# Two-layer block: delta-rule recurrence, then forgetting attention, each with gated feed-forward

A Trainium2 kernel in raw Bass, and a series of changes to it. Each change is traced through the code, then its result is given.

The kernel runs a prompt of 512 tokens and eight streams of 16 tokens through a recurrent layer and an attention layer, each followed by a gated feed-forward in two parts. The sync engine streams weight chunks into two slots of `raw`; the scalar engine copies each into `w_hi`, and the vector engine puts the rounding remainder into `w_lo`, so that `three` can form a product from three matmuls. PSUM banks are planned ahead with `take`, and the counters `bank_filled` and `bank_read` order the tensor engine against the engines that empty the banks. Small two-slot buffers such as `gate_e`, `gate_h`, `split_f`, `past_k` and `past_v` pass data between engines, each guarded by counting semaphores. The residual lives in `h`, which is scaled at the end and stored to `dst["y"]` tile by tile.

## The inputs

The reference program's inputs, by name, type and shape:

~~~text
x_prompt: float32 [1, 512, 1024]
x_sample: float32 [8, 16, 1024]
state_shift: float32 [1, 8, 1024]
state_wkv: float32 [1, 8, 16, 64, 64]
cache_k: float32 [8, 256, 16, 64]
cache_v: float32 [8, 256, 16, 64]
cache_logf: float32 [8, 256, 16]
ln1_g: float32 [2, 1024]
ln2_g: float32 [2, 1024]
w_gate: float32 [2, 1024, 2816]
w_up: float32 [2, 1024, 2816]
w_down: float32 [2, 2816, 1024]
mu: float32 [1, 6, 1024]
w_r: float32 [1, 1024, 1024]
w_k: float32 [1, 1024, 1024]
w_v: float32 [1, 1024, 1024]
w_o: float32 [1, 1024, 1024]
w0: float32 [1, 1024]
w1: float32 [1, 1024, 64]
w2: float32 [1, 64, 1024]
a0: float32 [1, 1024]
a1: float32 [1, 1024, 64]
a2: float32 [1, 64, 1024]
g1: float32 [1, 1024, 128]
g2: float32 [1, 128, 1024]
k_k: float32 [1, 1024]
k_a: float32 [1, 1024]
r_k: float32 [1, 16, 64]
lnx_g: float32 [1, 1024]
lnx_b: float32 [1, 1024]
kv_g: float32 [1024]
w_kvf: float32 [1024, 2064]
b_f: float32 [16]
w_q: float32 [1, 1024, 1024]
w_ob: float32 [1, 1024, 1024]
final_g: float32 [1024]
~~~

## The kernel

This version passes the check below. Parts that the changes do not touch are left out, as marked.

~~~python
import numpy as np
D = 1024
P = 128
NF = D // P
TP = 512
NS = 8
TS = 16
T = TP + NS * TS
HALF = T // 2
NT = T // P
NPT = TP // P
HD = 64
NH = D // HD
PAST = 256
FF = 2816
FFT = (12, 10)
CW = 256
EXT = TP + 1 + NS * (TS + 1)
LEVELS = (2, 4, 8, 16, 32, 64)
SAMPLE_LEVELS = 3
TABLE = {}
_at = 0
# ... lines 23 to 28 left out
TABLE_W = _at
VECTORS = ("ln1_0", "ln1_1", "ln2_0", "ln2_1", "mu0", "mu1", "mu2", "mu3", "mu4", "mu5", "w0", "a0", "k_k", "k_a",
           "r_k", "kv_g", "final_g", "lnx_g", "lnx_b")
NV = len(VECTORS)
def tables():
    t = np.zeros((P, TABLE_W), np.float32)
    def put(name, a):
        lo, hi = TABLE[name]
        t[:, lo:hi] = a
    row, col = np.arange(P)[:, None], np.arange(P)[None, :]
    put("ident", row == col)
    put("ones", 1.0)
    put("head_ones", row // HD == col // HD)
    put("strict_p", row < col)
    put("incl_p", row <= col)
    put("strict_s", (row < col) & (row // TS == col // TS))
    put("incl_s", (row <= col) & (row // TS == col // TS))
    put("pair", (row % 2 == 0) & (col == row + 1))
    lv = np.zeros((P, len(LEVELS), P // 2))
    for n, m in enumerate(LEVELS):
# ... lines 49 to 54 left out
    put("keep", keep[None, :])
    put("causal", np.where(col <= row, 0.0, -1e30))
    put("stream", row // TS == np.arange(NS)[None, :])
    put("head", row // HD == np.arange(2)[None, :])
# ... lines 59 to 67 left out
def sample_mask():
    m = np.full((P, NS, P), -1e30, np.float32)
    for q in range(TS):
        for s in range(NS):
            m[q::TS, s, s * TS:s * TS + q + 1] = 0.0
    return m.reshape(P, NS * P)
# ... lines 74 to 78 left out
    def ffn(layer):
        out, at = [], 0
        for part, tiles in enumerate(FFT):
            for n in range(tiles // 2):
                out += [(f"w_gate{layer}", at + n, full), (f"w_up{layer}", at + n, full)]
            at += tiles // 2
            out += [(f"w_down{layer}{part}", n, tiles // 2 * CW) for n in range(2 * D // CW)]
        return out
# ... lines 87 to 90 left out
def build(nc, src, dst):
# ... lines 92 to 94 left out
    ALU, ACT, AX = mybir.AluOpType, mybir.ActivationFunctionType, mybir.AxisListType
    MUL, ADD, SUB, MAX = ALU.mult, ALU.add, ALU.subtract, ALU.max
    GAMMA = float(np.exp(-0.5))
    start = 16512
    class Space:
        def __init__(self, at, end):
            self.at, self.end = at, end
        def __call__(self, name, shape, dt=F32, rows=P):
            size = 4 * int(np.prod(shape))
            assert self.at + size <= self.end, (name, self.at + size - self.end)
            t = nc.alloc_sbuf_tensor_at(name, [rows, *shape], dt, offset=self.at)
            self.at += (size + 31) // 32 * 32
            return t
# ... lines 108 to 135 left out
    squares = work("squares", [2, T])
    rms_inv = work("rms_inv", [T])
    rms_tmp = work("rms_tmp", [T])
    split_f = work("split_f", [2, T])
    gate_e = work("gate_e", [2, HALF])
    gate_h = work("gate_h", [2, HALF])
# ... lines 142 to 186 left out
    past = Space(rkv_end, arena_at)
    past_k = past("past_k", [2, NF, PAST])
    past_v = past("past_v", [2, PAST // P, D])
    logf = Space(work_at + 4 * 6 * T, rings_at)("logf", [T], rows=2 * NH)
    log_e = Space(work_at, rings_at)("log_e", [T], rows=2 * NH)
# ... lines 192 to 211 left out
    ps = nc.alloc_psum_tensor("ps", [P, 8, 512], F32)
    def tab(name, rows=P):
        lo, hi = TABLE[name]
        return table[0:rows, lo:hi]
    def col(name, k):
        n = VECTORS.index(name)
        return vec[:, n, k:k + 1]
    ident = tab("ident")
    def pair_of(bank, rows=P, n=HALF):
        return ps[0:rows, bank:bank + 2, 0:n]
    def halves(ap):
        return ap.rearrange("p (b n) -> p b n", b=2)
    semaphores = {}
    def S(name):
        if name not in semaphores:
            semaphores[name] = nc.alloc_semaphore(name)
        return semaphores[name]
    bank_filled = [nc.alloc_semaphore(f"bank{b}_filled") for b in range(8)]
    bank_read = [nc.alloc_semaphore(f"bank{b}_read") for b in range(8)]
    uses, owner, place = [0] * 8, [None] * 8, {}
    def take(key, bank, width=1):
        waits = sorted({owner[b] for b in range(bank, bank + width) if owner[b] is not None})
        place[key] = (bank, uses[bank], waits)
        uses[bank] += 1
        for b in range(bank, bank + width):
            owner[b] = (bank, uses[bank])
    def claim(pe, key):
        for bank, n in place[key][2]:
            pe.wait_ge(bank_read[bank], n)
        return place[key][0]
    def fill(mm, key):
        mm.then_inc(bank_filled[place[key][0]], 1)
    def filled(eng, key):
        bank, n, _ = place[key]
        eng.wait_ge(bank_filled[bank], n + 1)
        return bank
    def read(ins, key):
        ins.then_inc(bank_read[place[key][0]], 1)
    def emptied(eng, key):
        bank, n, _ = place[key]
        eng.wait_ge(bank_read[bank], n + 1)
    def emptied_at(*key):
        bank, n, _ = place[key]
        return bank_read[bank], n + 1
    def filled_at(*key):
        bank, n, _ = place[key]
        return bank_filled[bank], n + 1
# ... lines 259 to 262 left out
    C_R, C_K, C_V, C_O = (first_of[w] for w in ("w_r", "w_k", "w_v", "w_o"))
    C_KV, C_F, C_Q, C_OB = (first_of[w] for w in ("w_kv", "w_f", "w_q", "w_ob"))
    C_GU = [[first_of[f"w_gate{l}"], first_of[f"w_gate{l}"] + FFT[0] + 2 * D // CW] for l in (0, 1)]
    C_DN = [[first_of[f"w_down{l}{p}"] for p in (0, 1)] for l in (0, 1)]
    def lin_plan(c, n=4):
        for q in range(n):
            take(("lin", c, q), (c % 2) * 4 + q)
    MIXES = (("w", 1), ("a", 4), ("g", 5), ("r", 0), ("k", 2), ("v", 3))
    SAMPLE = NT - 1
    def ffn_plan(l):
        take(("rms", 1 + 2 * l), 6, 2)
        for part, tiles in enumerate(FFT):
            for n in range(tiles):
                lin_plan(C_GU[l][part] + n)
            for mc in range(D // CW):
                for q in range(4):
                    take(("down", l, part, mc, q), (mc % 2) * 4 + q)
# ... lines 280 to 327 left out
    ITEMS = [("s", s, half) for s in range(NS) for half in range(2)] + [("p", hd, n) for hd in range(NH) for n in range(NPT)]
    NI, NSI = len(ITEMS), 2 * NS
    def out_key(i):
        return ("out", i) if i < NSI else ("out_p", ITEMS[i][1] // 2)
    def ends_tile(i):
        return i >= NSI and (i - NSI) % (2 * NPT) == 2 * NPT - 1
# ... lines 334 to 345 left out
    USERS = ["w", "a", "g", "r", "k", "v", "o", "ffn0", "kv", "q", "ob", "ffn1"]
    use = {n: i for i, n in enumerate(USERS)}
    class Chain:
        def __init__(self, eng, name):
            self.eng, self.sem, self.n = eng, S(name), 0
        def mark(self, ins):
            ins.then_inc(self.sem, 1)
            self.n += 1
        def wait(self):
            self.eng.wait_ge(self.sem, self.n)
        def __call__(self, ins):
            self.mark(ins)
            self.wait()
    def load_chunk(sp, c):
        w, i, n = stream[c]
        if c >= 2:
            sp.wait_ge(S("w_lo_made"), c - 1)
        sp.dma_start(raw[:, c % 2, 0:n], src[w][i]).then_inc(S(f"raw{c % 2}_in"), 16)
    chunk_end = {0: filled_at("low", 2)}
    for c in list(range(C_R, C_V)) + list(range(C_O, C_O + 4)) + list(range(C_KV, C_KV + 4)) \
            + list(range(C_Q, C_Q + 4)) + list(range(C_OB, C_OB + 4)):
        chunk_end[c] = filled_at("lin", c, 3)
    for c in list(range(C_V, C_O)) + list(range(C_KV + 4, C_KV + 8)):
        chunk_end[c] = filled_at("lin", c, 2)
    chunk_end[C_F] = filled_at("f")
    for l in (0, 1):
        for part, tiles in enumerate(FFT):
            for n in range(tiles):
                chunk_end[C_GU[l][part] + n] = filled_at("lin", C_GU[l][part] + n, 3)
            for mc in range(D // CW):
                c = C_DN[l][part] + 2 * mc
# ... lines 377 to 382 left out
    def wait_chunk_used(eng, c):
        eng.wait_ge(*chunk_end[c])
    def make_hi(act, c):
        n = stream[c][2]
        act.wait_ge(S(f"raw{c % 2}_in"), 16 * (c // 2 + 1))
        if c >= 2:
            wait_chunk_used(act, c - 2)
        act.activation(w_hi[:, c % 2, 0:n], raw[:, c % 2, 0:n], ACT.Copy).then_inc(S("w_hi_made"), 1)
    def make_lo(dve, c):
        n = stream[c][2]
        dve.wait_ge(S("w_hi_made"), c + 1)
        dve.tensor_tensor(w_lo[:, c % 2, 0:n], raw[:, c % 2, 0:n], w_hi[:, c % 2, 0:n].bitcast(F32), SUB) \
           .then_inc(S("w_lo_made"), 1)
    def three(pe, out, w, wl, x, xl, start, stop):
        pe.matmul(out, w, x, start=start, stop=False)
        pe.matmul(out, w, xl, start=False, stop=False)
        return pe.matmul(out, wl, x, start=False, stop=stop)
    def chunk_views(c, tiles=NF, width=CW):
        n = tiles * width
        return (w_hi[:, c % 2, 0:n].rearrange("p (k n) -> p k n", k=tiles),
                w_lo[:, c % 2, 0:n].rearrange("p (k n) -> p k n", k=tiles))
    def wait_split(pe, user, k):
        pe.wait_ge(S("x_lo_made"), 8 * use[user] + k + 1)
    def pe_features(pe, c, user):
        pe.wait_ge(S("w_lo_made"), c + 1)
        hi, lo = chunk_views(c)
        for q in range(4):
            mt, t0 = q // 2, q % 2 * HALF
            bank = claim(pe, ("lin", c, q))
            for k in range(NF):
                if q == 0:
                    wait_split(pe, user, k)
                mm = three(pe, ps[:, bank, 0:HALF], hi[:, k, mt * P:(mt + 1) * P], lo[:, k, mt * P:(mt + 1) * P],
                           x_hi[:, k, t0:t0 + HALF], x_lo[:, k, t0:t0 + HALF], k == 0, k == NF - 1)
            fill(mm, ("lin", c, q))
    def pe_tokens(pe, c, user):
        pe.wait_ge(S("w_lo_made"), c + 1)
        hi, lo = chunk_views(c)
        for q in range(3):
            bank = claim(pe, ("lin", c, q))
            for t in range(2 * q, min(2 * q + 2, NT)):
                out = ps[:, bank, t % 2 * CW:(t % 2 + 1) * CW]
                for k in range(NF):
# ... lines 426 to 430 left out
                    mm = pe.matmul(out, xl, hi[:, k, :], start=False, stop=k == NF - 1)
            fill(mm, ("lin", c, q))
    def pe_pair(pe, key, c, width, user, m0=0):
        pe.wait_ge(S("w_lo_made"), c + 1)
        hi, lo = chunk_views(c, NF, width)
        bank = claim(pe, key)
        for b in range(2):
            for k in range(NF):
                wait_split(pe, user, k)
                t0 = b * HALF
                mm = three(pe, ps[:, bank + b, 0:HALF], hi[:, k, m0:m0 + P], lo[:, k, m0:m0 + P],
                           x_hi[:, k, t0:t0 + HALF], x_lo[:, k, t0:t0 + HALF], k == 0, k == NF - 1)
        fill(mm, key)
    def act_x_hi(act, user, k, source, source_made):
        act.wait_ge(*source_made)
        if use[user]:
            act.wait_ge(*user_end[USERS[use[user] - 1]])
        act.activation(x_hi[:, k, :], source, ACT.Copy).then_inc(S("x_hi_made"), 1)
    def dve_x_lo(dve, user, k, source):
        dve.wait_ge(S("x_hi_made"), 8 * use[user] + k + 1)
        dve.tensor_tensor(x_lo[:, k, :], source, x_hi[:, k, :].bitcast(F32), SUB).then_inc(S("x_lo_made"), 1)
    def added_key(j, m, half):
        if j in (1, 3):
            return ("lin", (C_O if j == 1 else C_OB) + m // 2, m % 2 * 2 + half)
        return ("down", j // 2 - 1, 1, m // 2, m % 2 * 2 + half)
    def act_rms(act, j, chain, sq, inv, tmp):
# ... lines 457 to 470 left out
    def pe_rms(pe, j, sq):
        bank = claim(pe, ("rms", j))
        for k in range(NF):
            pe.wait_ge(S("squared"), 8 * j + k + 1)
            for b in range(2):
                mm = pe.matmul(ps[:, bank + b, 0:HALF], tab("ones"), sq[:, k % 2, b * HALF:(b + 1) * HALF],
                               start=k == 0, stop=k == NF - 1)
            if k < NF - 1:
                mm.then_inc(S("summed"), 1)
        fill(mm, ("rms", j))
    def dve_rms(dve, j, chain, inv, tmp, tmp2):
        bank = filled(dve, ("rms", j))
        read(dve.tensor_scalar(halves(tmp[:, :]), pair_of(bank), 1.0 / D, 1e-5, MUL, ADD), ("rms", j))
        dve.wait_ge(S("root_made"), j + 1)
        chain(dve.tensor_tensor(tmp2, inv[:, :], inv[:, :], MUL))
        chain(dve.tensor_tensor(tmp2, tmp2, tmp[:, :], MUL))
        chain(dve.tensor_scalar(tmp2, tmp2, -0.5, 1.5, MUL, ADD))
        chain(dve.tensor_tensor(inv[:, :], inv[:, :], tmp2, MUL))
    NORM_USERS = ["ffn0", "kv", "q", "ffn1"]
    def source_event(user, k):
        return S("x_scaled"), 8 * NORM_USERS.index(user) + k + 1
    def dve_norm_split(dve, user, gain, before_lo=None):
        for k in range(NF + 1):
            if k < NF:
                if k >= 2:
                    dve.wait_ge(S("x_lo_made"), 8 * use[user] + k - 1)
                dve.scalar_tensor_tensor(split_f[:, k % 2, :], h[:, k, :], col(gain, k), rms_inv[:, :], MUL, MUL) \
                   .then_inc(S("x_scaled"), 1)
            if k:
                dve_x_lo(dve, user, k - 1, split_f[:, (k - 1) % 2, :])
    def act_norm_split(act, user):
        for k in range(NF):
            act_x_hi(act, user, k, split_f[:, k % 2, :], source_event(user, k))
    HID0 = [[0, 2 * FFT[0]], [2 * (FFT[0] + FFT[1]), 2 * (2 * FFT[0] + FFT[1])]]
    def pe_ffn(pe, l):
        for part, tiles in enumerate(FFT):
# ... lines 507 to 509 left out
            for mc in range(D // CW):
                for kc in range(2):
# ... lines 512 to 514 left out
                    for q in range(4):
# ... lines 516 to 518 left out
                        for k in range(kt):
                            kk_ = kc * kt + k
                            pe.wait_ge(S("hid_lo_made"), HID0[l][part] + 2 * kk_ + 2)
                            mm = three(pe, ps[:, bank, 0:HALF],
                                       hi[:, k, mt * P:(mt + 1) * P], lo[:, k, mt * P:(mt + 1) * P],
                                       hid_hi[:, kk_, t0:t0 + HALF], hid_lo[:, kk_, t0:t0 + HALF],
                                       kc == 0 and k == 0, kc == 1 and k == kt - 1)
                        if kc == 1:
                            fill(mm, key)
                        elif q == 3:
                            mm.then_inc(S("down_first_half"), 1)
    def act_ffn(act, l):
        for part, tiles in enumerate(FFT):
            for pair in range(tiles // 2):
                cg = C_GU[l][part] + 2 * pair
                make_hi(act, cg + 1)
                make_hi(act, cg + 2)
                for q in range(5):
                    n = HID0[l][part] + 4 * pair + q
                    if q < 4:
                        bank = filled(act, ("lin", cg, q))
                        if q >= 2:
                            emptied(act, ("lin", cg + 1, q - 2))
                        elif pair:
                            emptied(act, ("lin", cg - 1, q + 2))
                        act.activation(gate_e[:, q % 2, :], ps[:, bank, 0:HALF], ACT.Exp, scale=-1.0) \
                           .then_inc(S("gate_exp"), 1)
                    if q:
                        emptied(act, ("lin", cg + 1, q - 1))
                        if part or l:
                            act.wait_ge(*chunk_end[C_GU[l][part] - 1])
                        p = q - 1
                        t0 = p % 2 * HALF
                        act.activation(hid_hi[:, 2 * pair + p // 2, t0:t0 + HALF], gate_h[:, p % 2, :], ACT.Copy) \
                           .then_inc(S("hid_hi_made"), 1)
            for mc in range(D // CW):
                for kc in range(2):
                    c = C_DN[l][part] + 2 * mc + kc
                    if c + 1 < len(stream):
                        make_hi(act, c + 1)
    def dve_ffn(dve, l, chain):
        for part, tiles in enumerate(FFT):
            for pair in range(tiles // 2):
                cg = C_GU[l][part] + 2 * pair
                make_lo(dve, cg + 1)
                make_lo(dve, cg + 2)
                for q in range(5):
                    n = HID0[l][part] + 4 * pair + q
                    if q < 4:
                        e = gate_e[:, q % 2, :]
                        dve.wait_ge(S("gate_exp"), n + 1)
                        chain(dve.tensor_scalar(e, e, 1.0, None, ADD))
                        chain(dve.reciprocal(e, e))
                        read(dve.tensor_tensor(e, ps[:, place[("lin", cg, q)][0], 0:HALF], e, MUL), ("lin", cg, q))
                        emptied(dve, ("lin", cg, q))
                        bank = filled(dve, ("lin", cg + 1, q))
                        if n >= 2:
                            dve.wait_ge(S("hid_lo_made"), n - 1)
                        read(dve.tensor_tensor(gate_h[:, q % 2, :], ps[:, bank, 0:HALF], e, MUL), ("lin", cg + 1, q))
                    if q:
                        dve.wait_ge(S("hid_hi_made"), n)
                        p = q - 1
                        t0 = p % 2 * HALF
                        j = 2 * pair + p // 2
                        dve.tensor_tensor(hid_lo[:, j, t0:t0 + HALF], gate_h[:, p % 2, :],
                                          hid_hi[:, j, t0:t0 + HALF].bitcast(F32), SUB).then_inc(S("hid_lo_made"), 1)
            for mc in range(D // CW):
                for kc in range(2):
                    c = C_DN[l][part] + 2 * mc + kc
                    if c + 1 < len(stream):
                        make_lo(dve, c + 1)
                for q in range(4):
                    key = ("down", l, part, mc, q)
                    before = ("down", l, 0, mc, q) if part else ("lin", (C_OB if l else C_O) + mc, q)
                    add_to_h(dve, key, before, 2 * mc + q // 2, q % 2 * HALF)
    def add_to_h(dve, key, before, m, t0):
        bank = filled(dve, key)
        if before:
            emptied(dve, before)
        read(dve.tensor_tensor(h[:, m, t0:t0 + HALF], h[:, m, t0:t0 + HALF], ps[:, bank, 0:HALF], ADD), key)
    def tokens(ap, prompt, lead):
        if prompt:
            return ap[:, lead:lead + TP]
        return ap[:, TP + 1:EXT].rearrange("p (s t) -> p s t", s=NS)[:, :, lead:lead + TS]
    def plain(ap, prompt):
        return ap[:, 0:TP] if prompt else ap[:, TP:T].rearrange("p (s t) -> p s t", s=NS)
    def act_first(act, chain):
        make_hi(act, 0)
        act.wait_ge(S("shift_tab_in"), 16)
        act.activation(xn[:, :, TP + 1:EXT].rearrange("p k (s t) -> p k s t", s=NS)[:, :, :, 0], shift_tab[:, :, :],
                       ACT.Copy).then_inc(S("before_made"), 1)
        act_rms(act, 0, chain, squares0, rms_inv0, rms_tmp0)
        act.wait_ge(S("normed"), NF)
        act.activation(shift_out[:, :, :], xn[:, :, TP:EXT:TS + 1], ACT.Copy).then_inc(S("shift_out_made"), 1)
    def act_low(act, m):
        key = ("low", m)
        bank = filled(act, key)
        if m == 0:
            read(act.activation(halves(low_wa[0:64, :]), pair_of(bank)[0:64], ACT.Tanh), key)
        elif m == 1:
            read(act.activation(halves(low_wa[64:P, :]), pair_of(bank)[64:P], ACT.Copy), key)
        else:
            read(act.activation(halves(low_g[:, :]), pair_of(bank), ACT.Exp, scale=-1.0), key)
# ... lines 622 to 633 left out
    def dve_first(dve, chain):
# ... lines 635 to 641 left out
        for k in range(NF):
            for prompt in (True, False):
                ins = dve.scalar_tensor_tensor(tokens(xn[:, k, :], prompt, 1), plain(h[:, k, :], prompt),
                                               col("ln1_0", k), plain(rms_inv0[:, :], prompt), MUL, MUL)
            ins.then_inc(S("normed"), 1)
        dve.wait_ge(S("normed"), NF)
        for mi, (user, mu) in enumerate(MIXES):
            for k in range(NF + 1):
                e = 8 * mi + k
                if k < NF:
# ... lines 652 to 654 left out
                    for prompt in (True, False):
                        ins = dve.scalar_tensor_tensor(plain(mix_f[:, e % 2, :], prompt), plain(mix_x[:, e % 2, :], prompt),
                                                       col(f"mu{mu}", k), tokens(xn[:, k, :], prompt, 1), MUL, ADD)
                    ins.then_inc(S("mixed"), 1)
                if k:
# ... lines 660 to 687 left out
    def act_feature_groups(act, c, n, dst_t):
        for q in range(4):
            bank = filled(act, ("lin", c, q))
            read(act.activation(dst_t[:, 2 * n + q // 2, q % 2 * HALF:(q % 2 + 1) * HALF], ps[:, bank, 0:HALF], ACT.Copy),
                 ("lin", c, q))
    def act_token_groups(act, c, n):
        for q in range(3):
            bank = filled(act, ("lin", c, q))
            nt = min(2, NT - 2 * q)
            read(act.activation(v_tok[:, 2 * q:2 * q + nt, n * CW:(n + 1) * CW],
                                ps[:, bank, 0:nt * CW].rearrange("p (t n) -> p t n", t=nt), ACT.Copy), ("lin", c, q))
    def pe_first(pe):
        pe.wait_ge(S("tables_in"), 16 * 3)
        pe_rms(pe, 0, squares0)
        for m, user in enumerate("wag"):
            pe_pair(pe, ("low", m), 0, CW, user, 0 if m < 2 else P)
        for user, c0 in (("r", C_R), ("k", C_K)):
            for c in range(c0, c0 + 4):
                pe_features(pe, c, user)
        for c in range(C_V, C_O):
            pe_tokens(pe, c, "v")
    def first_half(ap, m, second=False):
        v = ap.rearrange("p (b c) -> p b c", c=2 * m) if len(ap.shape) == 2 else ap.rearrange("p u (b c) -> p u b c", c=2 * m)
        lo, hi = (m, 2 * m) if second else (0, m)
        return v[:, :, lo:hi] if len(ap.shape) == 2 else v[:, :, :, lo:hi]
    def units(n):
        return NT if n < SAMPLE_LEVELS else NPT
    def flat_pair(bank, n=T):
        return ps[:, bank:bank + 2, :].rearrange("p b n -> p (b n)")[:, 0:n]
    def rec_free(eng, f):
        if f == 0:
            eng.wait_ge(*chunk_end[C_O - 1])
            for q in range(3):
                emptied(eng, ("lin", C_O - 1, q))
            eng.wait_ge(S("shift_stored"), 16)
        else:
            eng.wait_ge(S("x_lo_made"), 8 * use["o"] + f)
# ... lines 725 to 869 left out
    def pe_inv_transposes(pe, key, hh, n):
        bank = claim(pe, key)
        for u in range(n):
            mm = pe.transpose(flat_pair(bank)[:, u * P:(u + 1) * P], inv_t[:, hh, u, :], ident)
        fill(mm, key)
# ... lines 875 to 950 left out
    def dve_rec(dve, f, chain):
        rec_free(dve, f)
        dve.tensor_scalar(kk[:, :], k_t[:, f, :], col("k_k", f), None, MUL).then_inc(S("kk_made"), 1)
        emptied(dve, ("zw", f))
        emptied(dve, ("za", f))
# ... lines 956 to 969 left out
        dve.tensor_tensor(c_sum[:, :], c_mid[:, :], sig_w[:, :], SUB).then_inc(S("sums_made"), 1)
        chain(dve.tensor_scalar(tmp_k[:, :], gate_a[:, :], col("k_a", f), one_minus_ka[:, f:f + 1], MUL, ADD))
        chain(dve.tensor_tensor(tmp_k[:, :], tmp_k[:, :], k_t[:, f, :], MUL))
        dve.wait_ge(S("kk_root"), f + 1)
# ... lines 974 to 993 left out
        for hh in range(2):
            if hh == 0:
                for u in range(NT):
                    emptied(dve, ("gram", f, 0, u))
            chain(dve.tensor_tensor(inv_t[:, hh, :, :], gram[:, hh, :, 0, :], tab("pair").unsqueeze(1).broadcast_to([P, NT, P]), MUL))
            dve.tensor_tensor(inv_t[:, hh, :, :], inv_t[:, hh, :, :], ident.unsqueeze(1).broadcast_to([P, NT, P]), ADD) \
               .then_inc(S("inv_grown"), 1)
# ... lines 1001 to 1066 left out
        bank = filled(dve, ("y_t", f))
        read(dve.tensor_scalar(out_f[:, :], flat_pair(bank), col("lnx_g", f), col("lnx_b", f), MUL, ADD), ("y_t", f))
        emptied(dve, ("y_t", f))
        bank = filled(dve, ("sv_t", f))
# ... lines 1071 to 1084 left out
            pe_features(pe, c, "q")
        for i in range(NI + 3):
            if i < NI:
                pe_scores(pe, i)
            if 2 <= i < NI + 2:
                key = ("prob", i - 2)
                pe.wait_ge(S("prob_normed"), i - 1)
                bank = claim(pe, key)
                for b in range(item_keys(i - 2) // P):
                    mm = pe.transpose(ps[:, bank, b * P:(b + 1) * P], prob[:, (i - 2) % 3, b * P:(b + 1) * P], ident)
                fill(mm, key)
            if i >= 3:
                pe_out(pe, i - 3)
    def item_keys(i):
        return PAST + P if i < NSI else (ITEMS[i][2] + 1) * P
    def pe_scores(pe, i):
        kind, a, n = ITEMS[i]
        bank = claim(pe, ("score", i))
        if kind == "s":
            fs = range(4 * n, 4 * n + 4)
            rows = c_stream[:, 8 * n:8 * n + 8, :]
            pe.wait_ge(S(f"past_k{a % 2}_in"), 16 * (a // 2 + 1))
            pe.wait_ge(S("q_stream_made"), a + 1)
            pe.wait_ge(S("c_stream_made"), a + 1)
            for f in fs:
                pe.matmul(ps[:, bank, 0:PAST], q_stream[:, f * P:(f + 1) * P], past_k[:, a % 2, f, :], start=f == fs[0], stop=False)
            pe.matmul(ps[:, bank, 0:PAST], rows, c_past[:, a, :], start=False, stop=True)
            for f in fs:
                pe.matmul(ps[:, bank, PAST:PAST + P], q_stream[:, f * P:(f + 1) * P], key_t[:, f, TP:T], start=f == fs[0], stop=False)
            mm = pe.matmul(ps[:, bank, PAST:PAST + P], rows, c_key[:, TP:T], start=False, stop=True)
        else:
            keys = (n + 1) * P
            pe.wait_ge(S("q_head_made"), a + 1)
            pe.matmul(ps[:, bank, 0:keys], q_head[:, a % 2, n * P:(n + 1) * P], key_t[:, a // 2, 0:keys], start=True, stop=False)
            mm = pe.matmul(ps[:, bank, 0:keys], c_query[:, n * P:(n + 1) * P], c_key_h[:, a % 2, 0:keys], start=False, stop=True)
        fill(mm, ("score", i))
    def pe_out(pe, i):
        kind, a, n = ITEMS[i]
        key = out_key(i)
        opens = i < NSI or (i - NSI) % (2 * NPT) == 0
        bank = claim(pe, key) if opens else place[key][0]
        emptied(pe, ("prob", i))
        if kind == "s":
            pe.wait_ge(S(f"past_v{a % 2}_in"), 16 * (a // 2 + 1))
            for f4 in range(4):
                f = 4 * n + f4
                for b in range(3):
                    v = past_v[:, a % 2, b, f * P:(f + 1) * P] if b < 2 else v_tok[:, SAMPLE, f * P:(f + 1) * P]
                    mm = pe.matmul(ps[:, bank, 32 * f4:32 * f4 + 32], v, prob_t[:, i % 2, b * P + 32 * f4:b * P + 32 * f4 + 32],
                                   start=b == 0, stop=b == 2)
        else:
            out = ps[a % 2 * HD:(a % 2 + 1) * HD, bank, n * P:(n + 1) * P]
            for b in range(n + 1):
                mm = pe.matmul(out, v_tok[:, b, a * HD:(a + 1) * HD], prob_t[:, i % 2, b * P:(b + 1) * P], start=b == 0, stop=b == n)
        if i < NSI or ends_tile(i):
            fill(mm, key)
        else:
            mm.then_inc(S("pv_done"), 1)
    def out_done(i):
        if i < NSI or ends_tile(i):
            return filled_at(*out_key(i))
        m = i - NSI
        return S("pv_done"), m - m // (2 * NPT) + 1
    def act_fox(act, chain):
        act_rms(act, 2, chain, squares, rms_inv, rms_tmp)
        act_norm_split(act, "kv")
        for c in range(C_KV, C_KV + 4):
# ... lines 1152 to 1166 left out
        for i in range(NI + 5):
# ... lines 1168 to 1183 left out
            if 0 <= j < NSI:
# ... lines 1185 to 1190 left out
                read(ins, key)
            elif NSI <= j < NI and ends_tile(j):
                f = ITEMS[j][1] // 2
                key = ("out_p", f)
# ... lines 1195 to 1197 left out
                if f >= 2:
                    act.wait_ge(S("x_lo_made"), 8 * use["ob"] + f - 1)
                act.activation(split_f[:, f % 2, TP:T], o_sample[:, f, :], ACT.Copy)
                read(act.activation(split_f[:, f % 2, 0:TP], ps[:, bank, :], ACT.Copy), key)
                act_x_hi(act, "ob", f, split_f[:, f % 2, :], emptied_at(*key))
    def dve_fox(dve, chain):
        dve_rms(dve, 2, chain, rms_inv, rms_tmp, squares[:, 0, :])
        dve_norm_split(dve, "kv", "kv_g")
        for c in range(C_KV, C_KV + 8):
# ... lines 1207 to 1231 left out
        def one(n):
            return tab("ones", 2 * NH)[:, 0:1].broadcast_to([2 * NH, n])
# ... lines 1234 to 1246 left out
        for i in range(NI + 6):
# ... lines 1248 to 1277 left out
            if NSI <= j < NI and ends_tile(j):
                f = ITEMS[j][1] // 2
                dve_x_lo(dve, "ob", f, split_f[:, f % 2, :])
    def dve_q_head(dve, a):
        dve.tensor_scalar(q_head[:, a % 2, :], query_t[:, a // 2, 0:TP], tab("head")[:, a % 2:a % 2 + 1], HD ** -0.5, MUL, MUL)
        dve.tensor_scalar(c_key_h[:, a % 2, :], c_key[:, 0:TP], tab("head_row", 2 * NH)[:, a:a + 1], None, MUL) \
           .then_inc(S("q_head_made"), 1)
    def pool_fox(pool, chain):
        pool.wait_ge(S("logf_made"), 1)
        for q in range(4):
            emptied(pool, ("lin", C_OB - 1, q))
        chain(pool.memset(q_stream[:, :], 0.0))
        for s in range(NS):
# ... lines 1291 to 1300 left out
    with block:
        @block.sync
        def _(sp):
            sp.dma_start(table[:, :], src["table"]).then_inc(S("tables_in"), 16)
            sp.dma_start(vec[:, :, :], src["vec"]).then_inc(S("tables_in"), 16)
            sp.dma_start(b_f[0:2 * NH, :], src["b_f"]).then_inc(S("tables_in"), 16)
            sp.dma_start(h[:, :, :], src["x"]).then_inc(S("x_in"), 16)
            sp.dma_start(shift_tab[:, :, :], src["shift"]).then_inc(S("shift_tab_in"), 16)
            load_chunk(sp, 0)
            load_chunk(sp, 1)
            sp.wait_ge(S("shift_out_made"), 1)
            sp.dma_start(dst["shift"], shift_out[:, :, :]).then_inc(S("shift_stored"), 16)
            for c in range(2, C_O):
                load_chunk(sp, c)
            rec_free(sp, 0)
            for f in range(NF):
                if f < 1:
                    sp.dma_start(low_wa2[:, 0, :], src["low_wa2"][0]).then_inc(S("low_wa2_in"), 16)
                    sp.dma_start(low_g2[:, 0, :], src["low_g2"][0]).then_inc(S("low_g2_in"), 16)
                if f:
                    sp.wait_ge(S("state_s_stored"), 16 * f)
                sp.dma_start(state_s[:, :, :], src["state"][f]).then_inc(S("state_s_in"), 16)
                if f + 1 < NF:
                    if f:
                        filled(sp, ("za", f - 1))
                        filled(sp, ("zg", f - 1))
                    sp.wait_ge(S("low_wa2_in"), 16 * (f + 1))
                    sp.dma_start(low_wa2[:, (f + 1) % 2, :], src["low_wa2"][f + 1]).then_inc(S("low_wa2_in"), 16)
                    sp.wait_ge(S("low_g2_in"), 16 * (f + 1))
                    sp.dma_start(low_g2[:, (f + 1) % 2, :], src["low_g2"][f + 1]).then_inc(S("low_g2_in"), 16)
                emptied(sp, ("state", f, NPT - 1))
                sp.dma_start(dst["state_p"][f], state_p[:, :]).then_inc(S("state_p_stored"), 16)
                sp.wait_ge(S("state_s_made"), f + 1)
                sp.dma_start(dst["state_s"][f], state_s[:, :, :]).then_inc(S("state_s_stored"), 16)
            sp.wait_ge(S("x_lo_made"), 8 * use["o"] + NF)
            sp.wait_ge(S("state_p_stored"), 16 * NF)
            sp.wait_ge(S("state_s_stored"), 16 * NF)
            load_chunk(sp, C_O)
            sp.dma_start(h[:, :, :], src["x"]).then_inc(S("x_again_in"), 16)
            for c in range(C_O + 1, C_OB):
                load_chunk(sp, c)
                if c == C_Q:
                    for n in (C_KV + 3,):
                        for q in range(4):
                            emptied(sp, ("lin", n, q))
                    sp.dma_start(dst["k"], key_t[:, :, :]).then_inc(S("kv_stored"), 16)
                if c == C_Q + 1:
                    for q in range(3):
                        emptied(sp, ("lin", C_F - 1, q))
                    sp.dma_start(dst["v"], v_tok[:, :, :]).then_inc(S("kv_stored"), 16)
            sp.wait_ge(*user_end["q"])
            sp.dma_start(log_past[:, :, :], src["past_logf"]).then_inc(S("log_past_in"), 16)
            sp.dma_start(s_mask[:, :, :], src["s_mask"]).then_inc(S("s_mask_in"), 16)
            for s in range(NS):
                if s >= 2:
                    filled(sp, ("score", 2 * s - 3))
                sp.dma_start(past_k[:, s % 2, :, :], src["past_k"][s]).then_inc(S(f"past_k{s % 2}_in"), 16)
                if s >= 2:
                    sp.wait_ge(*out_done(2 * s - 3))
                sp.dma_start(past_v[:, s % 2, :, :], src["past_v"][s]).then_inc(S(f"past_v{s % 2}_in"), 16)
                if s == 1:
                    sp.wait_ge(S("logf_made"), 1)
                    sp.dma_start(dst["logf"], logf[0:NH, :]).then_inc(S("logf_stored"), 16)
            sp.wait_ge(S("x_lo_made"), 8 * use["ob"] + NF)
            for c in range(C_OB, len(stream)):
                load_chunk(sp, c)
            for k in range(NF):
                sp.wait_ge(S("y_made"), k + 1)
                sp.dma_start(dst["y"][:, k, :], h[:, k, :]).then_inc(S("y_stored"), 16)
            sp.wait_ge(S("y_stored"), 16 * NF)
            sp.wait_ge(S("kv_stored"), 32)
            sp.wait_ge(S("logf_stored"), 16)
        @block.gpsimd
        def _(pool):
            chain = Chain(pool, "pool_step")
            pool_first(pool, chain)
            for f in range(NF):
                pool_rec(pool, f, chain)
            pool_fox(pool, chain)
        @block.scalar
        def _(act):
            chain = Chain(act, "act_step")
            act_first(act, chain)
            act_mixes(act, chain)
            for f in range(NF):
                act_rec(act, f, chain)
            for c in range(C_O, C_O + 5):
                make_hi(act, c)
            act_rms(act, 1, chain, squares, rms_inv, rms_tmp)
            act_norm_split(act, "ffn0")
            act_ffn(act, 0)
            act_fox(act, chain)
            for c in range(C_OB, C_OB + 5):
                make_hi(act, c)
            act_rms(act, 3, chain, squares, rms_inv, rms_tmp)
            act_norm_split(act, "ffn1")
            act.wait_ge(S("kv_stored"), 32)
            act_ffn(act, 1)
            act_rms(act, 4, chain, squares, rms_inv, rms_tmp)
        @block.tensor
        def _(pe):
# ... lines 1402 to 1415 left out
        def _(dve):
# ... lines 1417 to 1420 left out
            make_lo(dve, C_O)
            dve.wait_ge(S("x_again_in"), 16)
            for c in range(C_O, C_O + 4):
                make_lo(dve, c + 1)
                for q in range(4):
                    add_to_h(dve, ("lin", c, q), None, 2 * (c - C_O) + q // 2, q % 2 * HALF)
            dve_rms(dve, 1, chain, rms_inv, rms_tmp, squares[:, 0, :])
            dve_norm_split(dve, "ffn0", "ln2_0")
            dve_ffn(dve, 0, chain)
            dve_fox(dve, chain)
            make_lo(dve, C_OB)
            for c in range(C_OB, C_OB + 4):
                make_lo(dve, c + 1)
                for q in range(4):
                    n = c - C_OB
                    add_to_h(dve, ("lin", c, q), ("down", 0, 1, n, q), 2 * n + q // 2, q % 2 * HALF)
            dve_rms(dve, 3, chain, rms_inv, rms_tmp, squares[:, 0, :])
            dve_norm_split(dve, "ffn1", "ln2_1")
            dve_ffn(dve, 1, chain)
            dve_rms(dve, 4, chain, rms_inv, rms_tmp, squares[:, 0, :])
            for k in range(NF):
                dve.scalar_tensor_tensor(h[:, k, :], h[:, k, :], col("final_g", k), rms_inv[:, :], MUL, MUL) \
                   .then_inc(S("y_made"), 1)
def pack_chunks(w, tiles=NF, width=CW):
    k, n = w.shape
    a = w.reshape(k // P // tiles, tiles, P, n // width, width).transpose(3, 0, 2, 1, 4)
    return np.ascontiguousarray(a.reshape(-1, P, tiles * width))
def pack_inputs(i):
    a = {n: np.asarray(v) for n, v in i.items()}
    out = {}
    x = np.concatenate([a["x_prompt"].reshape(TP, D), a["x_sample"].reshape(NS * TS, D)])
    out["x"] = np.ascontiguousarray(x.T.reshape(NF, P, T).transpose(1, 0, 2))
    out["shift"] = np.ascontiguousarray(a["state_shift"][0].T.reshape(NF, P, NS).transpose(1, 0, 2))
    s = a["state_wkv"][0].reshape(NS, NF, 2, HD, HD).transpose(1, 2, 4, 0, 3)
    out["state"] = np.ascontiguousarray(s.reshape(NF, P, NS, HD))
    k = a["cache_k"].reshape(NS, PAST, NF, P).transpose(0, 3, 2, 1)
    out["past_k"] = np.ascontiguousarray(k)
    out["past_v"] = np.ascontiguousarray(a["cache_v"].reshape(NS, PAST // P, P, D).transpose(0, 2, 1, 3))
    lf = a["cache_logf"].transpose(2, 0, 1)
    out["past_logf"] = np.ascontiguousarray(np.concatenate([lf, lf]))
    out["b_f"] = np.ascontiguousarray(np.concatenate([a["b_f"], a["b_f"]])[:, None])
    flat = {"ln1_0": a["ln1_g"][0], "ln1_1": a["ln1_g"][1], "ln2_0": a["ln2_g"][0], "ln2_1": a["ln2_g"][1],
            "w0": a["w0"][0], "a0": a["a0"][0], "k_k": a["k_k"][0], "k_a": a["k_a"][0], "r_k": a["r_k"][0].reshape(D),
            "kv_g": a["kv_g"], "final_g": a["final_g"], "lnx_g": a["lnx_g"][0], "lnx_b": a["lnx_b"][0]}
    for n in range(6):
        flat[f"mu{n}"] = a["mu"][0, n]
# ... lines 1467 to 1482 left out
OUTPUTS = {"y": (P, NF, T), "shift": (P, NF, NS + 1), "state_p": (NF, P, HD), "state_s": (NF, P, NS, HD),
           "k": (P, NF, T), "v": (P, NT, D), "logf": (NH, T)}
def unpack_outputs(o):
    def rows(a):
        return a.transpose(2, 1, 0).reshape(a.shape[2], D)
# ... lines 1488 to 1499 left out
def kernel(**inputs):
# ... lines 1501 to 1504 left out
    packed = pack_inputs(inputs)
    arrays, src, dst = {}, {}, {}
    for name, a in packed.items():
        arrays[f"in_{name}"] = a
        src[name] = nc.dram_tensor(f"in_{name}", a.shape, mybir.dt.from_np(a.dtype), kind="ExternalInput").ap()
    for name, shape in OUTPUTS.items():
        dst[name] = nc.dram_tensor(f"out_{name}", shape, mybir.dt.float32, kind="ExternalOutput").ap()
    build(nc, src, dst)
    r = run_bass_kernel_spmd(nc, [arrays], core_ids=[0])
    return unpack_outputs({n: r.results[0][f"out_{n}"] for n in OUTPUTS})
~~~

## The check

Each version is built for the chip and then run in the instruction-level simulator with its race detector on. The run must end, and the outputs must be finite and agree with the reference within bounds. A version can fail by a data race (a PSUM bank conflict among them), a semaphore race, a deadlock, NaN or inf, wrong values, a read of memory that it has not written, or a refusal by the build. The simulator fills memory that was never written with NaN and refuses most reads of bytes that still belong to an earlier tile.

## Change 1, to the kernel above

~~~diff
--- before.py
+++ after.py
@@ -1103,7 +1103,7 @@
         if kind == "s":
             fs = range(4 * n, 4 * n + 4)
             rows = c_stream[:, 8 * n:8 * n + 8, :]
-            pe.wait_ge(S(f"past_k{a % 2}_in"), 16 * (a // 2 + 1))
+            pe.wait_ge(S("past_k_in"), 16 * (a + 1))
             pe.wait_ge(S("q_stream_made"), a + 1)
             pe.wait_ge(S("c_stream_made"), a + 1)
             for f in fs:
@@ -1125,7 +1125,7 @@
         bank = claim(pe, key) if opens else place[key][0]
         emptied(pe, ("prob", i))
         if kind == "s":
-            pe.wait_ge(S(f"past_v{a % 2}_in"), 16 * (a // 2 + 1))
+            pe.wait_ge(S("past_v_in"), 16 * (a + 1))
             for f4 in range(4):
                 f = 4 * n + f4
                 for b in range(3):
@@ -1354,10 +1354,12 @@
             for s in range(NS):
                 if s >= 2:
                     filled(sp, ("score", 2 * s - 3))
-                sp.dma_start(past_k[:, s % 2, :, :], src["past_k"][s]).then_inc(S(f"past_k{s % 2}_in"), 16)
+                    sp.wait_ge(S("past_k_in"), 16 * s)
+                sp.dma_start(past_k[:, s % 2, :, :], src["past_k"][s]).then_inc(S("past_k_in"), 16)
                 if s >= 2:
                     sp.wait_ge(*out_done(2 * s - 3))
-                sp.dma_start(past_v[:, s % 2, :, :], src["past_v"][s]).then_inc(S(f"past_v{s % 2}_in"), 16)
+                    sp.wait_ge(S("past_v_in"), 16 * s)
+                sp.dma_start(past_v[:, s % 2, :, :], src["past_v"][s]).then_inc(S("past_v_in"), 16)
                 if s == 1:
                     sp.wait_ge(S("logf_made"), 1)
                     sp.dma_start(dst["logf"], logf[0:NH, :]).then_inc(S("logf_stored"), 16)
@@ -1366,7 +1368,7 @@
                 load_chunk(sp, c)
             for k in range(NF):
                 sp.wait_ge(S("y_made"), k + 1)
-                sp.dma_start(dst["y"][:, k, :], h[:, k, :]).then_inc(S("y_stored"), 16)
+                sp.dma_start(dst["y"][:, k, :], split_f[:, k % 2, :]).then_inc(S("y_stored"), 16)
             sp.wait_ge(S("y_stored"), 16 * NF)
             sp.wait_ge(S("kv_stored"), 32)
             sp.wait_ge(S("logf_stored"), 16)
@@ -1439,7 +1441,9 @@
             dve_ffn(dve, 1, chain)
             dve_rms(dve, 4, chain, rms_inv, rms_tmp, squares[:, 0, :])
             for k in range(NF):
-                dve.scalar_tensor_tensor(h[:, k, :], h[:, k, :], col("final_g", k), rms_inv[:, :], MUL, MUL) \
+                if k >= 2:
+                    dve.wait_ge(S("y_stored"), 16 * (k - 1))
+                dve.scalar_tensor_tensor(split_f[:, k % 2, :], h[:, k, :], col("final_g", k), rms_inv[:, :], MUL, MUL) \
                    .then_inc(S("y_made"), 1)
 def pack_chunks(w, tiles=NF, width=CW):
     k, n = w.shape
~~~

The change merges the paired `past_k` and `past_v` load semaphores into `past_k_in` and `past_v_in`, adds waits before later loads, and sends the final output through `split_f`. Two things are to be checked: whether `past_k_in` and `past_v_in` at `16 * (a + 1)` mean that stream `a` has fully landed, and whether `y_stored` at `16 * (k - 1)` means that store `k - 2` has finished reading `split_f`.

`sp` runs `for s in range(NS)`, and the new `sp.wait_ge(S("past_k_in"), 16 * s)` stands under `if s >= 2`. The `past_k` loads for s = 0 and s = 1 therefore go out with no wait on `past_k_in` between them, each adding 16. At its first item `pe_scores` has a = 0 and waits for `16 * (a + 1)` = 16. The Trainium skill's DMA page says that a transfer's 16 is counted by engines that finish independently, and that two transfers in flight on one semaphore fill each other's count. Eight engines done with both loads give 16 while the other eight still owe stream 0. PE can then read `past_k[:, 0, f, :]` partly loaded. `past_v_in` has the same pair of opening loads.

Stores of `split_f` follow `y_made` alone, with no wait on `y_stored` between them. At k = 2 DVE waits for `y_stored` at 16, which stores 0 and 1 can reach jointly while store 0 still reads half 0. This second fault comes later, since the final scaling follows attention and the last feed-forward.

Verdict: it fails with a semaphore race.

Result: the version failed with a semaphore race.

~~~text
SemaphoreRace: PE (I-14755) waits for semaphore $136 past_k_in >= 16, which can be met by SP (I-393) (incremented it to 16) and also by SP (I-395) (incremented it to 32): on hardware the wait may pass after either.
~~~

## Change 2, to the kernel above

~~~diff
--- before.py
+++ after.py
@@ -539,8 +539,6 @@
                         bank = filled(act, ("lin", cg, q))
                         if q >= 2:
                             emptied(act, ("lin", cg + 1, q - 2))
-                        elif pair:
-                            emptied(act, ("lin", cg - 1, q + 2))
                         act.activation(gate_e[:, q % 2, :], ps[:, bank, 0:HALF], ACT.Exp, scale=-1.0) \
                            .then_inc(S("gate_exp"), 1)
                     if q:
@@ -573,7 +571,7 @@
                         emptied(dve, ("lin", cg, q))
                         bank = filled(dve, ("lin", cg + 1, q))
                         if n >= 2:
-                            dve.wait_ge(S("hid_lo_made"), n - 1)
+                            dve.wait_ge(S("hid_hi_made"), n - 1)
                         read(dve.tensor_tensor(gate_h[:, q % 2, :], ps[:, bank, 0:HALF], e, MUL), ("lin", cg + 1, q))
                     if q:
                         dve.wait_ge(S("hid_hi_made"), n)
~~~

The change removes the wait in `act_ffn` on the previous pair's up-projection reads, and makes `dve_ffn` wait on `hid_hi_made` instead of `hid_lo_made` before writing `gate_h`. Two things are to be checked: whether each half of `gate_e` has been read by the previous pair before `ACT.Exp` rewrites it, and whether both readers of a `gate_h` half are done before it is rewritten.

The last reader of a `gate_e` half is the DVE multiply that writes `gate_h` and marks `("lin", cg + 1, q)` as read. At q = 0 and q = 1 of a new pair, `ACT.Exp` rewrites the halves that tiles 2 and 3 of the previous pair used. In that previous pair ACT already ran `emptied(act, ("lin", cg + 1, q - 1))` at q = 3 and q = 4, which waits for the marks of tiles 2 and 3. As `cg` advances by 2 per pair, the removed line named these same two marks. Both halves are free without it.

Tile n rewrites the `gate_h` half of tile n - 2. ACT's copy of tile n - 2 raises `hid_hi_made` to n - 1, so the new wait covers that reader. DVE issued the subtraction of tile n - 2 before tile n's add, reciprocal and multiply, each waited on by `chain` or `emptied(dve, ("lin", cg, q))`. Here all three, issued behind the subtraction, have completed. Both readers are done.

Verdict: it passes the check.

Result: the version passed the check.

## Change 3, on top of change 2

~~~diff
--- before.py
+++ after.py
@@ -571,7 +571,7 @@
                         emptied(dve, ("lin", cg, q))
                         bank = filled(dve, ("lin", cg + 1, q))
                         if n >= 2:
-                            dve.wait_ge(S("hid_hi_made"), n - 1)
+                            dve.wait_ge(S("hid_lo_made"), n - 1)
                         read(dve.tensor_tensor(gate_h[:, q % 2, :], ps[:, bank, 0:HALF], e, MUL), ("lin", cg + 1, q))
                     if q:
                         dve.wait_ge(S("hid_hi_made"), n)
~~~

The change makes `dve_ffn` wait on `hid_lo_made` instead of `hid_hi_made`, at the same count, before it writes a half of `gate_h`. Two things are to be checked: whether `hid_lo_made` can reach `n - 1` from subtractions issued ahead of this wait, and whether that count means that the copy into `hid_hi` and the subtraction into `hid_lo` have both finished reading that half.

In `dve_ffn` the subtraction of tile p = q - 1 is issued at step q, after that step's write of `gate_h` if it has one, and adds 1 to `hid_lo_made`. Let b be `HID0[l][part] + 4 * pair`, the number of subtractions issued before the pair. At q = 2 and q = 3 this pair has already issued q - 1 of them, giving b + q - 1 = n - 1. At q = 1 it has issued none, and b equals n - 1. At q = 0 the count is b = n, one more than needed. Each subtraction waits only for ACT's copy of a `gate_h` tile that DVE wrote earlier, so the wait depends on nothing behind itself.

Tile n uses half `q % 2`, last used by tile n - 2. The subtraction of tile n - 2 brings `hid_lo_made` to n - 1, and that increment is attached to the instruction, so it fires on completion. The same subtraction was preceded by a wait for `hid_hi_made` at n - 1, which ACT's copy of tile n - 2 supplies. The count therefore means that both readers have finished with the half.

Verdict: it passes the check.

Result: the version passed the check.

## Change 4, to the kernel above

~~~diff
--- before.py
+++ after.py
@@ -573,7 +573,7 @@
                         emptied(dve, ("lin", cg, q))
                         bank = filled(dve, ("lin", cg + 1, q))
                         if n >= 2:
-                            dve.wait_ge(S("hid_lo_made"), n - 1)
+                            dve.wait_ge(S("hid_hi_made"), n - 1)
                         read(dve.tensor_tensor(gate_h[:, q % 2, :], ps[:, bank, 0:HALF], e, MUL), ("lin", cg + 1, q))
                     if q:
                         dve.wait_ge(S("hid_hi_made"), n)
~~~

The change makes `dve_ffn` wait on `hid_hi_made` instead of `hid_lo_made`, at the same count, before it writes a half of `gate_h`. Two things are to be checked: whether the earlier subtraction into `hid_lo` has read that half of `gate_h` before the new write, and whether `hid_hi_made` at `n - 1` means that the scalar engine's copy from that half has finished.

Tile n writes `gate_h[:, q % 2, :]`, the half of tile n - 2. The subtraction of tile n - 2 into `hid_lo` is issued on DVE one step after tile n - 2 was written, ahead of everything in tile n's step. That step then runs two `chain` instructions, the add and the reciprocal on `e`, and a multiply followed by `emptied(dve, ("lin", cg, q))`. DVE waits for the completion of each of the three before it reaches the `gate_h` write. Three completed instructions of DVE, all issued behind the subtraction, stand here. The subtraction has read its half.

On ACT, the copy from tile t of `gate_h` into `hid_hi` carries the increment that takes `hid_hi_made` to t + 1. The value n - 1 is therefore the completed copy of tile n - 2, the one that read this half. For n = 2 the wait is for 1, which is tile 0's copy. DVE already waited for that same value before issuing the subtraction of tile n - 2, so the new wait cannot block it.

Verdict: it passes the check.

Result: the version passed the check.
